# Two hybrid layers: state-space model, attention heads and gated projections

A Trainium2 kernel in Tile, and a series of changes to it. Each change is traced through the code, then its result is given.

The kernel takes 768 tokens in six tiles through a first layer with a state-space part and attention heads, and a second layer with sixteen attention heads. `c.xh` and `c.xl` hold the high and low parts of the activations; `wtile` loads and splits weights, and three products per block accumulate in PSUM. After each weight tile `fill` advances `c.now`, emits the deferred stores that are due and runs one entry of `c.q`, so that scan, attention and normalisation work is interleaved with the matmuls. `store` puts a DMA to DRAM into `c.late`, and `flush` runs the whole queue and then emits every store. The framework places its waits from the accesses in the order in which the code emits them, and it hands a slot on only after all accessors of its tile.

## The inputs

The reference program's inputs, by name, type and shape:

~~~text
x_prompt: float32 [1, 512, 2048]
x_sample: float32 [1, 256, 2048]
even_w_in: float32 [1, 2048, 4608]
even_w_out: float32 [1, 2048, 2048]
ssm_a_re: float32 [1, 2, 64, 64]
ssm_a_im: float32 [1, 2, 64, 64]
ssm_log_dt: float32 [1, 2, 64]
ssm_b_re: float32 [1, 64, 64, 16]
ssm_b_im: float32 [1, 64, 64, 16]
ssm_c_re: float32 [1, 2, 64, 16, 64]
ssm_c_im: float32 [1, 2, 64, 16, 64]
ssm_d: float32 [1, 1024]
ssm_glu_w: float32 [1, 1024, 1024]
ssm_glu_b: float32 [1, 1024]
attn_q_norm: float32 [1, 128]
attn_k_norm: float32 [1, 128]
odd_w_in: float32 [1, 2048, 8192]
odd_w_out: float32 [1, 2048, 2048]
ln_g: float32 [2, 2048]
ln_b: float32 [2, 2048]
~~~

## The kernel

This version passes the check below. Parts that the changes do not touch are left out, as marked.

~~~python
import math
import concourse.bass as bass
from concourse import mybir
F32 = mybir.dt.float32
F32R = mybir.dt.float32r
I32 = mybir.dt.int32
AF = mybir.ActivationFunctionType
ALU = mybir.AluOpType
AX = mybir.AxisListType
class Ctx:
    pass
MAGIC = 12582912.0
SWAP = list(range(16, 32)) + list(range(16))
def exp_dve(nc, pool, x, n, nm):
    v = nc.vector
    t = lambda s: pool.tile([128, n], F32, name=f"{nm}_{s}")
    xc, k, r, h = t("xc"), t("k"), t("r"), t("h")
    v.tensor_scalar(out=xc, in0=x, scalar1=-170.0, scalar2=None, op0=ALU.max)
    v.tensor_scalar(out=k, in0=xc, scalar1=1.4426950408889634, scalar2=MAGIC, op0=ALU.mult, op1=ALU.add)
    v.tensor_scalar(out=k, in0=k, scalar1=MAGIC, scalar2=None, op0=ALU.subtract)
    v.scalar_tensor_tensor(out=r, in0=k, scalar=-0.693359375, in1=xc, op0=ALU.mult, op1=ALU.add)
    v.scalar_tensor_tensor(out=r, in0=k, scalar=2.12194440e-4, in1=r, op0=ALU.mult, op1=ALU.add)
# ... lines 23 to 27 left out
    i1 = pool.tile([128, n], I32, name=f"{nm}_i1")
    i2 = pool.tile([128, n], I32, name=f"{nm}_i2")
# ... lines 30 to 37 left out
def sincos_dve(nc, pool, z, n, nm):
    v = nc.vector
    t = lambda s: pool.tile([128, n], F32, name=f"{nm}_{s}")
# ... lines 41 to 74 left out
def ssm_tables(tc, nat, psp, ident, a_re, a_im, log_dt, std):
    nc = tc.nc
    v = nc.vector
    t = lambda s: nat.tile([128, 64], F32, name=s)
    are, aim = t("are"), t("aim")
    ldt = nat.tile([128, 1], F32, name="ldt")
# ... lines 81 to 89 left out
    pr = nat.tile([128, 9, 64], F32, name="pr")
    pi = nat.tile([128, 9, 64], F32, name="pi")
# ... lines 92 to 109 left out
    for m, n in ((1, 1), (2, 2), (4, 4)):
# ... lines 111 to 113 left out
        w1 = nat.tile([128, n, 64], F32, name=f"pw{m}")
# ... lines 115 to 118 left out
        w2 = nat.tile([128, n, 64], F32, name=f"pv{m}")
# ... lines 120 to 122 left out
    tt = nat.tile([128, 20, 4, 2, 16], F32, name="tt")
# ... lines 124 to 131 left out
    st = nat.tile([128, 8, 20, 2, 8], F32, name="stall")
    def four(j0):
        ps = psp.tile([128, 512], F32, tag="ps", name="ps_st")
        for i in range(4):
            nc.tensor.transpose(ps[:, 128 * i:128 * i + 128], tt[:, j0 + i].rearrange("p h r l -> p (h r l)"), ident)
        for i in range(4):
            src = ps[:, 128 * i:128 * i + 128].rearrange("p (d b g) -> p d b g", d=2, b=8)
            dst = st[:, :, j0 + i].rearrange("p b d g -> p d b g")
            nc.scalar.copy(dst, src)
    store = lambda: nc.sync.dma_start(std.rearrange("b q x -> q b x"), st.rearrange("p b j d g -> p b (j d g)"))
    return [lambda j0=j0: four(j0) for j0 in range(0, 20, 4)] + [store]
class Ssm:
    def __init__(self, c, lng, tab, std, ins):
        self.c, self.lng, self.tab, self.std, self.ins = c, lng, tab, std, ins
        self.s = [Ctx() for _ in range(8)]
        nc = c.nc
        self.dsk = lng.tile([128, 16], F32, name="dsk")
        d_sk = ins["d"]
        for jj in range(4):
            src = d_sk[0].rearrange("(s x) -> x s", x=64)[32 * (jj // 2):32 * (jj // 2) + 32]
            nc.sync.dma_start(self.dsk[32 * jj:32 * jj + 32], src)
    def ps(self, name):
        return self.c.psp.tile([128, 512], F32, tag="ps", name=name)
    def load(self, b):
        nc, s, tab = self.c.nc, self.s[b], self.tab
        s.st = self.lng.tile([128, 20, 2, 8], F32, name="st", bufs=2)
        nc.sync.dma_start(s.st, self.std[b].rearrange("q (j d g) -> q j d g", j=20, d=2))
        s.bst = tab.tile([128, 8, 16], F32, name="bst")
# ... lines 160 to 163 left out
        s.cn = tab.tile([128, 2, 2, 64], F32, name="cnat")
        for r, src in ((0, self.ins["c_re"]), (1, self.ins["c_im"])):
            nc.sync.dma_start(s.cn[:, r], src[0, :, 8 * b:8 * b + 8].rearrange("d g c p -> (g c) d p"))
    def cmat(self, b):
        nc, s, tab = self.c.nc, self.s[b], self.tab
        cp = tab.tile([128, 2, 4, 2, 16], F32, name="cperm")
        for r, sg in ((0, 1.0), (1, -1.0)):
            nc.scalar.mul(cp[:, :, :, r], s.cn[:, r].rearrange("p d (h l) -> p d h l", l=16), sg)
        ps = self.ps("ps_c")
        for d in range(2):
            nc.tensor.transpose(ps[:, 128 * d:128 * d + 128], cp[:, d].rearrange("p h r l -> p (h r l)"), self.c.ident)
        s.cst = tab.tile([128, 2, 8, 16], F32, name="cst")
        nc.scalar.copy(s.cst.rearrange("p d g c -> p (d g c)"), ps[:, 0:256])
    def rotate(self, e, out, st, j, n, x, sx, op, d, gs, tag):
        pt = lambda j: st[:, j:j + n, d, gs].rearrange("p j g -> p g j").unsqueeze(3).to_broadcast([128, 4, n, 16])
        xt = lambda a: a[:, d, gs].unsqueeze(2).to_broadcast([128, 4, n, 16])
        tmp = self.tab.tile([128, 4, 9, 16], F32, tag=tag, name=tag)[:, :, 0:n]
        e.tensor_tensor(out=tmp, in0=pt(9 + j), in1=xt(sx), op=ALU.mult)
        e.tensor_tensor(out=out, in0=pt(j), in1=xt(x), op=ALU.mult)
        e.tensor_tensor(out=out, in0=out, in1=tmp, op=op)
    def inward(self, b):
        nc, s, tab, v = self.c.nc, self.s[b], self.tab, self.c.nc.vector
        st = s.st
        swb = tab.tile([128, 8, 16], F32, name="swb")
        v.stream_shuffle(swb, s.bst, SWAP)
        bb = s.bb = tab.tile([128, 2, 8, 16], F32, name="bb", bufs=2)
        t2 = tab.tile([128, 2, 8, 16], F32, tag="swbb", name="bb2", bufs=1)
# ... lines 191 to 196 left out
        swbb = tab.tile([128, 2, 8, 16], F32, name="swbb", bufs=1)
        v.stream_shuffle(swbb, bb, SWAP)
        s.win = {}
        for d in range(2):
            for hf in range(2):
                win = s.win[d, hf] = tab.tile([128, 4, 8, 16], F32, name="win", bufs=4)
                e, tag = (nc.gpsimd, "tmpg") if d else (v, "tmpv")
                self.rotate(e, win, st, d, 8, bb, swbb, ALU.add, d, slice(4 * hf, 4 * hf + 4), tag)
    def outward(self, b):
        nc, s, tab, v = self.c.nc, self.s[b], self.tab, self.c.nc.vector
        swc = tab.tile([128, 2, 8, 16], F32, name="swc")
        v.stream_shuffle(swc, s.cst, SWAP)
        ca = s.ca = self.lng.tile([128, 2, 8, 9, 16], F32, name="ca", bufs=2)
        for d in range(2):
            for hf in range(2):
                gs = slice(4 * hf, 4 * hf + 4)
                e, tag = (nc.gpsimd, "tmpg") if hf else (v, "tmpv")
                self.rotate(e, ca[:, d, gs], s.st, 0, 9, s.cst, swc, ALU.subtract, d, gs, tag)
    def rows(self, b, u):
        nc, s, c = self.c.nc, self.s[b], self.c
        s.u = u
        def first(hf):
            if hf == 0:
                s.h = self.lng.tile([96, 8, 8, 16], F32, tag="hy", name="uh")
            ps = self.ps("ps_h")
            for i in range(4):
                nc.tensor.transpose(ps[0:96, 128 * i:128 * i + 128], s.u[:, 4 * hf + i::8], c.ident)
            hv = s.h.rearrange("p g s c -> p s g c")
            hv = hv[:, 7:3:-1] if hf == 0 else hv[:, 3::-1]
            nc.scalar.copy(hv, ps[0:96].rearrange("p (i g c) -> p i g c", i=4, g=8))
        def second(hf):
            if hf == 0:
                s.ug = self.lng.tile([128, 8, 96], F32, name="ug", bufs=2)
            ps = self.ps("ps_u")
            for i in range(4):
                nc.tensor.transpose(ps[:, 96 * i:96 * i + 96], s.h[:, 4 * hf + i].rearrange("p s c -> p (s c)"), c.ident[0:96, 0:96])
            nc.scalar.copy(s.ug[:, 4 * hf:4 * hf + 4].rearrange("p g n -> p (g n)"), ps[:, 0:384])
        return [lambda: (first(0), first(1)), lambda: (second(0), second(1))]
    def ends(self, b):
        nc, s, c = self.c.nc, self.s[b], self.c
        wts = {}
        def trans(d, hf):
            ps = self.ps("ps_w")
            for i in range(4):
                nc.tensor.transpose(ps[:, 128 * i:128 * i + 128], s.win[d, hf][:, i].rearrange("p s c -> p (s c)"), c.ident)
            wt = wts[d, hf] = self.tab.tile([128, 4, 128], F32, name="wint", bufs=2)
            nc.scalar.copy(wt.rearrange("p g q -> p (g q)"), ps)
        def mm(d, hf):
            if d == 0 and hf == 0:
                s.xs = self.lng.tile([128, 16, 96], F32, name="xs", bufs=2)
# ... lines 247 to 260 left out
    def lags(self, b):
# ... lines 262 to 274 left out
        kf = self.tab.tile([128, 2, 15, 16], F32, name="kf")
# ... lines 276 to 282 left out
        kd = s.kd = c.kdp.tile([8, 16, 240], F32, name="kd")
# ... lines 284 to 286 left out
    def spread(self, b):
        nc, s = self.c.nc, self.s[b]
        s.m = self.lng.tile([128, 8, 128], F32, name="mtoep")
        for st_ in range(8):
            nc.sync.dma_start(s.m[16 * st_:16 * st_ + 16], s.kd[:, :, 16 * st_:16 * st_ + 128].rearrange("g c x -> c g x"))
    def scan(self, b):
        nc, s, v, tab = self.c.nc, self.s[b], self.c.nc.vector, self.lng
        xs = s.xs
        a8 = tab.tile([128, 2, 16], F32, name="a8")
# ... lines 296 to 298 left out
        for i in range(63):
# ... lines 300 to 303 left out
            sw = tab.tile([128, 16, 2], F32, name="sc_sw", bufs=2)
            p1 = tab.tile([128, 16, 2], F32, name="sc_p1", bufs=2)
            v.stream_shuffle(sw[:, :, 0:n], x0, SWAP)
            v.tensor_tensor(out=p1[:, :, 0:n], in0=x0, in1=a8[:, 0].unsqueeze(2).to_broadcast(bc), op=ALU.mult)
            v.tensor_tensor(out=x1, in0=x1, in1=p1[:, :, 0:n], op=ALU.add)
            v.tensor_tensor(out=sw[:, :, 0:n], in0=sw[:, :, 0:n], in1=a8[:, 1].unsqueeze(2).to_broadcast(bc), op=ALU.mult)
            v.tensor_tensor(out=x1, in0=x1, in1=sw[:, :, 0:n], op=ALU.add)
    def outs(self, b, store):
        nc, s, c, v = self.c.nc, self.s[b], self.c, self.c.nc.vector
        lng = self.lng
        def back():
            s.xb = lng.tile([128, 8, 96], F32, tag="xy", name="xb")
            nc.scalar.copy(s.xb[:, :, 0:64], s.xs[:, 8:16, 63::-1])
            nc.scalar.copy(s.xb[:, :, 64:96], s.xs[:, 8:16, 95:63:-1])
            s.ysb = lng.tile([96, 8, 8, 16], F32, tag="hy", name="ysb")
        def mm(hf):
            ps = self.ps("ps_y")
            for i in range(4):
                g = 4 * hf + i
                o = ps[0:96, 128 * i:128 * i + 128]
                nc.tensor.matmul(o, s.ug[:, g], s.m[:, g], start=True, stop=False)
                nc.tensor.matmul(o, s.xs[:, g], s.ca[:, 0, g, 1:9].rearrange("p j c -> p (j c)"), start=False, stop=False)
                nc.tensor.matmul(o, s.xb[:, g], s.ca[:, 1, g, 0:8].rearrange("p j c -> p (j c)"), start=False, stop=True)
            nc.scalar.copy(s.ysb.rearrange("p t g c -> p g t c")[:, 4 * hf:4 * hf + 4],
                           ps[0:96].rearrange("p (g t c) -> p g t c", g=4, t=8))
        def fin():
            yh = lng.tile([128, 768], F32, tag="uy", name="yh")
# ... lines 331 to 336 left out
            y2 = lng.tile([128, 768], F32, tag="xy", name="y2")
            nc.scalar.activation(out=y2, in_=yh, func=AF.Square, scale=8.0)
            v.tensor_scalar(out=y2, in0=y2, scalar1=0.044715, scalar2=1.0, op0=ALU.mult, op1=ALU.add)
            nc.gpsimd.tensor_tensor(out=y2, in0=y2, in1=yh, op=ALU.mult)
            nc.scalar.activation(out=y2, in_=y2, func=AF.Tanh, scale=8.0 * math.sqrt(2.0 / math.pi))
            v.scalar_tensor_tensor(out=yh, in0=y2, scalar=1.0, in1=yh, op0=ALU.add, op1=ALU.mult)
            store(b, yh)
        return [back, lambda: mm(0), lambda: mm(1), fin]
ALPHA = float(4 ** 0.25)
SQ128 = 128.0 ** 0.5
TOK = 768
HALF = 384
SEQS = ((0, 4), (4, 2))
def split_sb(nc, src, hi, lo, eng=None):
    nc.scalar.copy(hi, src)
    (eng or nc.gpsimd).tensor_tensor(out=lo, in0=src, in1=hi.bitcast(F32), op=ALU.subtract)
def split_ps(nc, src, hi, lo):
    nc.scalar.copy(hi, src)
    nc.vector.tensor_tensor(out=lo, in0=src, in1=hi.bitcast(F32), op=ALU.subtract)
def ps_tile(c, name):
    return c.psp.tile([128, 512], F32, tag="ps", name=name)
def wtile(c, src):
    nc = c.nc
    a, b = src.shape[1], src.shape[2]
    raw = c.wraw.tile([128, 512], F32, tag="wr", name="wr")
    nc.sync.dma_start(raw.rearrange("p (a b) -> p a b", a=a), src)
    hi = c.whi.tile([128, 512], F32R, tag="wh", name="wh")
    lo = c.wlo.tile([128, 512], F32R, tag="wl", name="wl")
    split_sb(nc, raw, hi, lo, c.weng)
    return hi.rearrange("p (a b) -> p a b", a=a), lo.rearrange("p (a b) -> p a b", a=a)
def fill(c, n=1):
    c.now += 1
    settle(c)
    for _ in range(n):
        if c.q:
            c.q.pop(0)()
def nop():
    pass
def flush(c):
    while c.q:
        c.q.pop(0)()
    settle(c, 0)
def store(c, dst, src, wait=1):
    c.late.append((c.now + wait, dst, src))
def settle(c, all_but=None):
    rest = []
    for n, dst, src in c.late:
        if all_but is None and n > c.now:
            rest.append((n, dst, src))
        else:
            c.nc.scalar.dma_start(dst, src)
    c.late = rest
def wf(w, h, f0):
    return w[512 * h:512 * h + 512, f0:f0 + 128].rearrange("(k p) f -> p k f", p=128)
def proj_f(c, cols, nk, apart=False):
    nc = c.nc
    out = [[ps_tile(c, "pa"), ps_tile(c, "pb")] for _ in cols]
    ws = {}
    def run(n, h, halves):
        if (n, h) not in ws:
            ws[n, h] = wtile(c, wf(cols[n][0], h, cols[n][1]))
        hi, lo = ws[n, h]
        for j in range(4):
            k = 4 * h + j
            for i, (wt, xt) in enumerate(((hi, c.xh), (hi, c.xl), (lo, c.xh))):
                for s in halves:
                    nc.tensor.matmul(out[n][s][:, 0:HALF], wt[:, j], xt[k][:, HALF * s:HALF * s + HALF],
                                     start=k == 0 and i == 0, stop=k == nk - 1 and i == 2)
        fill(c)
    if not apart:
        for h in range(nk // 4):
            for n in range(len(cols)):
                run(n, h, (0, 1))
    else:
        for s in range(2):
            for n in range(len(cols)):
                for h in range(nk // 4):
                    run(n, h, (s,))
            flush(c)
    return out
def halves(ps):
    return tuple((p[:, 0:HALF], slice(HALF * s, HALF * s + HALF)) for s, p in enumerate(ps))
def proj_t(c, w, f0, width, kord, toks=range(6), each=None, ws=None):
    ws = {} if ws is None else ws
    nc = c.nc
    per = 512 // width
    banks = [ps_tile(c, f"pt{i}") for i in range((len(toks) + per - 1) // per)]
    view = {t: banks[i // per][:, width * (i % per):width * (i % per) + width] for i, t in enumerate(toks)}
    kk = 512 // width
    n = len(kord)
    for q in range(0, n, kk):
        k0 = kord[q]
        if k0 not in ws:
            ws[k0] = wtile(c, w[128 * k0:128 * (k0 + kk), f0:f0 + width].rearrange("(k p) f -> p k f", p=128))
        hi, lo = ws[k0]
        for j in range(kk):
            k = k0 + j
            first, last = q == 0 and j == 0, q == n - kk and j == kk - 1
            if each:
                each(k)
            for ti, t in enumerate(toks):
                tok = slice(128 * t, 128 * t + 128)
                ends = ti % per == per - 1 or ti == len(toks) - 1
                for i, (xt, wt) in enumerate(((c.xh, hi), (c.xh, lo), (c.xl, hi))):
                    nc.tensor.matmul(view[t], xt[k][:, tok], wt[:, j], start=first and i == 0 and ti % per == 0,
                                     stop=last and i == 2 and ends)
        fill(c)
    return banks, view
def x_blocks(x_p, x_s, cols):
    return ((slice(0, 4), x_p[0, :, cols].rearrange("(t p) f -> p t f", p=128)),
            (slice(4, 6), x_s[0, :, cols].rearrange("(t p) f -> p t f", p=128)))
def load_x(c, pool, x_p, x_s):
    nc = c.nc
    for j in range(8):
        xt = pool.tile([128, 6, 256], F32, tag="xin", name="xin", bufs=3)
        for sl, src in x_blocks(x_p, x_s, slice(256 * j, 256 * j + 256)):
            nc.sync.dma_start(xt[:, sl], src)
        for kk in range(2):
            k = 2 * j + kk
            for t0 in (0, 3):
                ps = ps_tile(c, "ps_x")
                for i in range(3):
                    nc.tensor.transpose(ps[:, 128 * i:128 * i + 128], xt[:, t0 + i, 128 * kk:128 * kk + 128], c.ident)
                tok = slice(128 * t0, 128 * t0 + HALF)
                split_ps(nc, ps[:, 0:HALF], c.xh[k][:, tok], c.xl[k][:, tok])
def qk_tables(c, pool, g_src, scale, cosn, sinn):
    nc = c.nc
    g = pool.tile([128, 128], F32, tag="qkg", name="qkg", bufs=1)
# ... lines 465 to 467 left out
    cg = pool.tile([128, 6, 128], F32, tag="qkc", name="qkc", bufs=1)
    sg = pool.tile([128, 6, 128], F32, tag="qks", name="qks", bufs=1)
# ... lines 470 to 478 left out
def qk_block(c, pool, banks, cg, sg, dst):
    nc = c.nc
    def trans(i, qr):
        pt = ps_tile(c, "ps_q")
        for hd in range(2):
            for tt in range(2):
                o0 = 256 * hd + 128 * tt
                nc.tensor.transpose(pt[:, o0:o0 + 128], qr[:, 2 * tt + hd], c.ident)
        qt = pool.tile([128, 2, 256], F32, tag="qst", name="qst", bufs=2)
        nc.scalar.copy(qt.rearrange("p h n -> p (h n)"), pt)
        for hd in range(2):
            store(c, dst(hd, i), qt[:, hd])
    for i in range(3):
        qn = pool.tile([128, 4, 128], F32, tag="qn", name="qn", bufs=2)
        nc.scalar.copy(qn.rearrange("p a e -> p (a e)"), banks[i])
        sq = pool.tile([128, 4, 128], F32, tag="qsq", name="qsq", bufs=2)
        nc.scalar.activation(out=sq.rearrange("p a e -> p (a e)"), in_=banks[i], func=AF.Square)
        ss = pool.tile([128, 4], F32, tag="qss", name="qss", bufs=3)
# ... lines 497 to 500 left out
        qr = pool.tile([128, 4, 128], F32, tag="qr", name="qr", bufs=2)
# ... lines 502 to 514 left out
def gate(c, ps, out):
    nc = c.nc
    for p, sl in halves(ps):
        nc.scalar.activation(out=out[:, sl], in_=p, func=AF.Tanh, scale=0.5)
        nc.vector.scalar_tensor_tensor(out=out[:, sl], in0=out[:, sl], scalar=1.0, in1=p, op0=ALU.add, op1=ALU.mult)
class Attn:
    def __init__(self, c, pool, table=None):
        self.c, self.pool, self.table = c, pool, table
        self.units, self.n = [], 0
    def add(self, head):
        for t0, nt in SEQS:
            seq = Ctx()
            seq.head, seq.t0, seq.nt = head, t0, nt
            for i in range(nt):
                self.units.append((seq, i))
    def step(self):
        u, n = self.units, self.n
        if n < len(u):
            self.scores(*u[n])
        if 0 <= n - 2 < len(u):
            self.turn(*u[n - 2])
        if 0 <= n - 3 < len(u) and u[n - 3][1] == u[n - 3][0].nt - 1:
            self.values(u[n - 3][0])
        self.n += 1
    def left(self):
        return len(self.units) + 3 - self.n
    def scores(self, seq, i):
# ... lines 542 to 549 left out
        st = pool.tile([128, 4], F32, tag="sst", name="sst", bufs=6)
        p = pool.tile([128, 512], F32, tag="pp", name="pp", bufs=3)[:, 0:nk]
        if self.table is None:
            nc.vector.tensor_reduce(out=st[:, 0:1], in_=s, axis=AX.X, op=ALU.max, negate=True)
            nc.scalar.activation(out=p, in_=s, func=AF.Exp, bias=st[:, 0:1], scale=1.0, accum_out=st[:, 1:2])
        else:
            nc.vector.tensor_tensor_reduce(out=p, in0=s, in1=self.table[:, 384 - 128 * i:384 - 128 * i + nk],
                                           scale=1.0 / SQ128, scalar=-3e38, op0=ALU.add, op1=ALU.max, accum_out=st[:, 0:1])
            nc.vector.tensor_scalar(out=st[:, 0:1], in0=st[:, 0:1], scalar1=-1.0, scalar2=None, op0=ALU.mult)
            nc.scalar.activation(out=p, in_=p, func=AF.Exp, bias=st[:, 0:1], scale=1.0, accum_out=st[:, 1:2])
        nc.vector.reciprocal(out=st[:, 2:3], in_=st[:, 1:2])
        nc.vector.tensor_scalar(out=p, in0=p, scalar1=st[:, 2:3], scalar2=0.5, op0=ALU.mult, op1=ALU.mult)
# ... lines 562 to 564 left out
    def turn(self, seq, i):
        c, nc, pool = self.c, self.c.nc, self.pool
        nt = seq.nt
        if i == 0:
            seq.pt = [pool.tile([128, nt, 128 * nt], F32R, tag=f"pt{x}{nt}", name=f"pt{x}{nt}") for x in "hl"]
        ps = ps_tile(c, "ps_pt")
        for j in range(nt):
            nc.tensor.transpose(ps[:, 128 * j:128 * j + 128], seq.ps[i][:, 128 * j:128 * j + 128], c.ident)
        pv = ps[:, 0:128 * nt].rearrange("p (j q) -> p j q", j=nt)
        split_ps(nc, pv, *(t[:, :, 128 * i:128 * i + 128] for t in seq.pt))
    def values(self, seq):
        c, nc = self.c, self.c.nc
        nt = seq.nt
        o = ps_tile(c, "ps_o")[:, 0:128 * nt]
        ph, pl = seq.pt
        for j in range(nt):
            vh, vl = seq.head.v(seq.t0 + j)
            for x, (a, b) in enumerate(((vh, ph), (vh, pl), (vl, ph))):
                nc.tensor.matmul(o, a, b[:, j], start=j == 0 and x == 0, stop=j == nt - 1 and x == 2)
        seq.head.done(o, seq.t0, nt)
BLOCKS = ((0, 256), (256, 512), (768, 512), (1280, 512), (1792, 256))
PAIRS = ((0, 1), (2, 3), (4, 5))
def out_block(c, view, res, z, stats, c0, width):
    nc = c.nc
    for t, ps in view.items():
        for i in range(width // 256):
            x = c0 + 256 * i
            nc.vector.scalar_tensor_tensor(out=z[:, t, x:x + 256], in0=res[i][:, t], scalar=ALPHA,
                                           in1=ps[:, 256 * i:256 * i + 256], op0=ALU.mult, op1=ALU.add)
            nc.vector.bn_stats(out=stats[:, t, x // 256], in_=z[:, t, x:x + 256])
def row_stats(c, pool, stats, t):
    nc = c.nc
    mv = pool.tile([128, 2], F32, tag="mv", name="mv", bufs=6)
    nc.vector.bn_aggr(out=mv, in_=stats[:, t])
    nc.vector.tensor_scalar(out=mv[:, 1:2], in0=mv[:, 1:2], scalar1=1e-5, scalar2=None, op0=ALU.add)
    nc.gpsimd.tensor_tensor(out=mv[:, 1:2], in0=mv[:, 1:2], in1=c.mhalf[:, 0:1], op=ALU.pow)
    return mv
def hybrid_kernel(tc, x_p, x_s, w_in0, w_out0, a_re, a_im, log_dt, b_re, b_im, c_re, c_im, d_sk, glu_w, glu_b,
# ... lines 603 to 605 left out
    PS, DR = bass.MemoryType.PSUM, bass.MemoryType.DRAM
    with ExitStack() as es:
        pool = lambda n, b, **k: es.enter_context(tc.tile_pool(name=n, bufs=b, **k))
        rpool = lambda n: tc.tile_pool(name=n, bufs=1, side="right")
        c = Ctx()
        c.nc, c.tc, c.q, c.weng = nc, tc, [], nc.gpsimd
        c.late, c.now = [], 0
        const = pool("const", 1)
        actp = pool("act", 1)
        wes = es.enter_context(ExitStack())
        def wpools(n):
            wes.close()
            c.wraw, c.whi, c.wlo = (wes.enter_context(tc.tile_pool(name=a, bufs=b)) for a, b in
                                    (("wraw", 3 if n < 6 else 2), ("whi", n), ("wlo", n)))
        wpools(4)
        c.psp = pool("psp", 8, space=PS)
        dr, c.kdp = pool("dr", 1, space=DR), pool("kdp", 2, space=DR)
        c.xh = [actp.tile([128, TOK], F32R, name=f"xh{k}") for k in range(16)]
        c.xl = [actp.tile([128, TOK], F32R, name=f"xl{k}") for k in range(16)]
        std = dr.tile([8, 128, 320], F32, name="std")
        yd = dr.tile([8, 128, TOK], F32, name="yd")
        qd = dr.tile([8, 128, TOK], F32, name="qd")
        kd = dr.tile([2, 128, TOK], F32, name="kd2")
        vd = dr.tile([2, 128, 6, 128], F32, name="vd")
        gd = dr.tile([16, 128, TOK], F32, name="gd")
        ad = dr.tile([8, 128, TOK], F32, name="ad")
        nd = dr.tile([128, 6, 2048], F32, name="nd")
        md = dr.tile([16, 128, TOK], F32, name="md")
        c.ident = const.tile([128, 128], F32, name="ident")
        nc.sync.dma_start(c.ident, c_ident)
        c.eye = const.tile([128, 16], F32, name="eye")
        c.mhalf = const.tile([128, 4], F32, name="mhalf")
        gbh = const.tile([128, 8], F32, name="gbh")
        lgT = const.tile([128, 16], F32, name="lgT")
        lbT = const.tile([128, 16], F32, name="lbT")
        w0 = w_in0[0]
        with rpool("nat") as nat:
            load_x(c, nat, x_p, x_s)
            nc.gpsimd.memset(c.mhalf, -0.5)
            nc.sync.dma_start(c.eye, c_eye)
            nc.sync.dma_start(gbh, glu_b[0].rearrange("(k p) -> p k", p=128))
            nc.scalar.mul(gbh, gbh, 0.5)
            nc.sync.dma_start(lgT, ln_g[0].rearrange("(k p) -> p k", p=128))
            nc.sync.dma_start(lbT, ln_b[0].rearrange("(k p) -> p k", p=128))
            c.q += ssm_tables(tc, nat, c.psp, c.ident, a_re, a_im, log_dt, std)
            start = proj_f(c, [(w0, 0), (w0, 3584)], 16)
            flush(c)
        with rpool("lng") as lng:
            def gate_tile(f, ps):
                g = lng.tile([128, TOK], F32, tag="gt", name="gt", bufs=2)
                gate(c, ps, g)
                store(c, gd[f], g)
            def store_y(b, y):
                store(c, yd[b], y)
            with rpool("tab") as tab:
                ssm = Ssm(c, lng, tab, std, dict(b_re=b_re, b_im=b_im, c_re=c_re, c_im=c_im, d=d_sk))
# ... lines 662 to 665 left out
                for b in range(8):
                    ps = start if b == 0 else proj_f(c, [(w0, 128 * b)], 16)
                    u = lng.tile([128, TOK], F32, tag="u", name="u")
                    for p, sl in halves(ps[0]):
# ... lines 670 to 673 left out
                    if b < 7:
                        ssm.load(b + 1)
                        c.q.append(lambda b=b: (ssm.lags(b), ssm.inward(b + 1), ssm.scan(b)))
                    else:
                        c.q.append(lambda b=b: (ssm.lags(b), ssm.scan(b)))
                    if b:
                        o = ssm.outs(b - 1, store_y)
                        c.q += [lambda o=o: (o[0](), o[1]()), o[2], o[3]]
                    c.q.append(lambda b=b: (ssm.spread(b), b < 7 and (ssm.cmat(b + 1), ssm.outward(b + 1))))
                    if b:
                        gate_tile(8 + b, proj_f(c, [(w0, 3584 + 128 * b)], 16)[0])
# ... lines 685 to 688 left out
            with rpool("qkp") as qp:
                cosn = qp.tile([128, 6, 64], F32, name="cosn")
                sinn = qp.tile([128, 6, 64], F32, name="sinn")
# ... lines 692 to 694 left out
                banks, _ = proj_t(c, w0, 3072, 256, range(16))
                qk_block(c, qp, banks, cg, sg, lambda hd, i: kd[hd, :, 256 * i:256 * i + 256])
                cg, sg = qk_tables(c, qp, qn_g, 1.0, cosn, sinn)
                banks, _ = proj_t(c, w0, 3328, 256, range(16))
                for i in range(3):
                    vt = qp.tile([128, 512], F32, tag="qn", name="vt", bufs=2)
# ... lines 701 to 709 left out
        def load_split(pool, src, hi, lo, bufs, eng=None):
            raw = pool.tile([128, TOK], F32, tag="ld", name="ld", bufs=bufs)
            nc.sync.dma_start(raw, src)
            split_sb(nc, raw, hi, lo, eng)
        with rpool("pb") as pb:
            pair = lambda tag, bufs: [pb.tile([128, TOK], F32R, tag=tag + x, name=tag + x, bufs=bufs) for x in "hl"]
            kvs = {}
            def load_kv(kv):
                k, v = pair("k", 2), pair("v", 2)
                load_split(pb, kd[kv], *k, 3)
                load_split(pb, vd[kv].rearrange("p t f -> p (t f)"), *v, 3)
                kvs[kv] = k, v
            class Head0:
                def __init__(self, h):
                    self.h, self.kv = h, h // 4
                def load(self):
                    self.qq = pair("q", 2)
                    load_split(pb, qd[self.h], *self.qq, 3)
                def q(self):
                    if not hasattr(self, "qq"):
                        self.load()
                    return self.qq
                def k(self):
                    return kvs[self.kv][0]
                def v(self, t):
                    return [a[:, 128 * t:128 * t + 128] for a in kvs[self.kv][1]]
                def done(self, o, t0, nt):
                    if t0 == 0:
                        self.g = pb.tile([128, TOK], F32, tag="gl", name="gl", bufs=1)
                        nc.sync.dma_start(self.g, gd[8 + self.h])
                        self.mx = pb.tile([128, TOK], F32, tag="mx", name="mx", bufs=1)
                    tok = slice(128 * t0, 128 * (t0 + nt))
                    nc.vector.tensor_tensor(out=self.mx[:, tok], in0=o, in1=self.g[:, tok], op=ALU.mult)
                    split_sb(nc, self.mx[:, tok], c.xh[8 + self.h][:, tok], c.xl[8 + self.h][:, tok])
            att = Attn(c, pb)
            heads = [Head0(h) for h in range(8)]
            load_kv(0)
            heads[0].load()
            for k in range(8):
                load_split(pb, yd[k], c.xh[k], c.xl[k], 3, nc.vector if k % 2 else None)
            for h in heads:
                att.add(h)
            def step():
                n = att.n
                if n % 6 == 1 and n // 6 + 1 < 8:
                    heads[n // 6 + 1].load()
                if n == 13:
                    load_kv(1)
                att.step()
            nst = att.left()
            c.q += [lambda: (step(), step(), step())] * (nst // 3)
            fill(c, 1)
            for f in range(8):
                ps = proj_f(c, [(glu_w[0], 128 * f)], 8)[0]
                g = pb.tile([128, TOK], F32, tag="g2", name="g2", bufs=1)
                nc.sync.dma_start(g, gd[f])
                y = pb.tile([128, TOK], F32, tag="y2", name="y2", bufs=1)
                nc.sync.dma_start(y, yd[f])
                th = pb.tile([128, TOK], F32, tag="th", name="th", bufs=1)
                for p, sl in halves(ps):
                    nc.scalar.activation(out=th[:, sl], in_=p, func=AF.Tanh, bias=gbh[:, f:f + 1], scale=2.0)
                nc.vector.scalar_tensor_tensor(out=y, in0=th, scalar=1.0, in1=y, op0=ALU.add, op1=ALU.mult)
                nc.gpsimd.tensor_tensor(out=y, in0=y, in1=g, op=ALU.mult)
                store(c, ad[f], y)
            flush(c)
            while att.left() > 0:
                step()
            for k in range(8):
                load_split(pb, ad[k], c.xh[k], c.xl[k], 3, nc.vector if k % 2 else None)
        wpools(8)
        c.weng = nc.vector
        korder = [8, 9, 10, 11, 12, 13, 14, 15, 0, 1, 2, 3, 4, 5, 6, 7]
        with rpool("po") as po:
            z = po.tile([128, 6, 2048], F32, name="z")
            stats = po.tile([128, 6, 8, 6], F32, name="stats")
            def turn0(t):
                mv = row_stats(c, po, stats, t)
                nc.vector.tensor_scalar(out=z[:, t], in0=z[:, t], scalar1=mv[:, 0:1], scalar2=mv[:, 1:2],
                                        op0=ALU.subtract, op1=ALU.mult)
                tok = slice(128 * t, 128 * t + 128)
                def four(k0):
                    ps = ps_tile(c, "ps_n")
                    for i in range(4):
                        nc.tensor.transpose(ps[:, 128 * i:128 * i + 128], z[:, t, 128 * (k0 + i):128 * (k0 + i) + 128], c.ident)
                    for i in range(4):
                        k = k0 + i
                        tmp = po.tile([128, 128], F32, tag="tln", name="tln", bufs=8)
                        p = ps[:, 128 * i:128 * i + 128]
                        nc.scalar.activation(out=c.xh[k][:, tok], in_=p, func=AF.Identity,
                                             scale=lgT[:, k:k + 1], bias=lbT[:, k:k + 1])
                        nc.vector.tensor_scalar(out=tmp, in0=p, scalar1=lgT[:, k:k + 1], scalar2=lbT[:, k:k + 1],
                                                op0=ALU.mult, op1=ALU.add)
                        (nc.gpsimd if i % 2 else nc.vector).tensor_tensor(
                            out=c.xl[k][:, tok], in0=tmp, in1=c.xh[k][:, tok].bitcast(F32), op=ALU.subtract)
                c.q.extend([nop] * 2 + [lambda k0=k0: four(k0) for k0 in range(0, 16, 4)])
                store(c, nd[:, t], z[:, t])
            def residual0(x):
                res = po.tile([128, 6, 256], F32, tag="res", name="res", bufs=3)
                for sl, src in x_blocks(x_p, x_s, slice(x, x + 256)):
                    nc.sync.dma_start(res[:, sl], src)
                return res
            for c0, width in BLOCKS:
                res = [residual0(x) for x in range(c0, c0 + width, 256)]
                if c0 + width < 2048:
                    _, view = proj_t(c, w_out0[0], c0, width, korder)
                    out_block(c, view, res, z, stats, c0, width)
                else:
                    ws = {}
                    for toks in PAIRS:
                        _, view = proj_t(c, w_out0[0], c0, width, korder, toks, ws=ws)
                        out_block(c, view, res, z, stats, c0, width)
                        for t in toks:
                            turn0(t)
            w1 = w_in1[0]
            first = proj_f(c, [(w1, 0), (w1, 2048)], 16, apart=True)
        wpools(4)
        with rpool("pc") as pc:
            cos1 = pc.tile([32, TOK], F32, name="cos1")
            sin1 = pc.tile([32, TOK], F32, name="sin1")
            nc.sync.dma_start(cos1, c_rope1[0])
            nc.sync.dma_start(sin1, c_rope1[1])
            mixt = pc.tile([128, 896], F32, name="mixt")
            nc.sync.dma_start(mixt, c_mix)
            att = Attn(c, pc, mixt)
            def qk(ps, tag):
                t = pc.tile([128, TOK], F32, tag="raw", name="raw", bufs=2)
                for p, sl in halves(ps):
                    nc.scalar.copy(t[:, sl], p)
                sh = pc.tile([32, TOK], F32, tag="sh", name="sh", bufs=1)
                nc.vector.stream_shuffle(sh, t[0:32], SWAP)
                nc.gpsimd.tensor_tensor(out=sh, in0=sh, in1=sin1, op=ALU.mult)
                nc.vector.tensor_tensor(out=t[0:32], in0=t[0:32], in1=cos1, op=ALU.mult)
                nc.vector.tensor_tensor(out=t[0:32], in0=t[0:32], in1=sh, op=ALU.add)
                r = [pc.tile([128, TOK], F32R, tag=tag + x, name=tag + x) for x in "hl"]
                split_sb(nc, t, *r)
                return r
            class Head1:
                def __init__(self, h):
                    self.h = h
                def q(self):
                    return self.qq
                def k(self):
                    return self.kk
                def v(self, t):
                    return [a[:, t] for a in self.vv]
                def done(self, o, t0, nt):
                    if t0 == 0:
                        self.o = pc.tile([128, TOK], F32, tag="o1", name="o1", bufs=2)
                    nc.scalar.copy(self.o[:, 128 * t0:128 * (t0 + nt)], o)
                def finish(self):
                    nc.gpsimd.tensor_tensor(out=self.o, in0=self.o, in1=self.g, op=ALU.mult)
                    if self.h < 15:
                        store(c, md[self.h], self.o)
                    else:
                        split_sb(nc, self.o, c.xh[15], c.xl[15])
            for hp in range(8):
                pair_ = [Head1(2 * hp), Head1(2 * hp + 1)]
                if hp == 0:
                    pair_[0].qq, pair_[0].kk = qk(first[0], "q"), qk(first[1], "k")
                banks, view = proj_t(c, w1, 4096 + 256 * hp, 256, range(16))
                for i, hd in enumerate(pair_):
                    hd.vv = [pc.tile([128, 6, 128], F32R, tag=f"v{i}{x}", name=f"v{i}{x}") for x in "hl"]
                    for b in range(3):
                        src = banks[b].rearrange("p (t f) -> p t f", t=2)[:, :, 128 * i:128 * i + 128]
                        split_ps(nc, src, *(a[:, 2 * b:2 * b + 2] for a in hd.vv))
                for hd in pair_:
                    h = hd.h
# ... lines 877 to 881 left out
                    flush(c)
                    c.q += [nop, nop] + [att.step] * (6 if not last else att.left())
                    if h:
                        c.q.insert(6, prev.finish)
                    if last:
                        c.q.append(hd.finish)
                    pg = proj_f(c, [(w1, 6144 + 128 * h)], 16)[0]
                    hd.g = pc.tile([128, TOK], F32, tag="g1", name="g1", bufs=2)
                    gate(c, pg, hd.g)
                    prev = hd
            def mix_in(k):
                if k < 15:
                    load_split(pc, md[k], c.xh[k], c.xl[k], 2, nc.vector)
            c.weng = nc.gpsimd
            for k in range(3):
                mix_in(k)
            def each(k):
                mix_in(k + 3)
                if k == 14:
                    flush(c)
# ... lines 902 to 904 left out
        with rpool("pd") as pd:
            z = pd.tile([128, 6, 2048], F32, name="z1")
            stats = pd.tile([128, 6, 8, 6], F32, name="stats1")
            def residual1(x):
                cols = slice(x, x + 256)
                res = pd.tile([128, 6, 256], F32, tag="res", name="res1", bufs=2)
                nc.sync.dma_start(res, nd[:, :, cols])
                lg = pd.tile([128, 256], F32, tag="lgb", name="lgb", bufs=1)
                lb = pd.tile([128, 256], F32, tag="lbb", name="lbb", bufs=1)
                nc.sync.dma_start(lg, ln_g[0:1, cols].to_broadcast([128, 256]))
                nc.sync.dma_start(lb, ln_b[0:1, cols].to_broadcast([128, 256]))
                bc = lambda a: a.unsqueeze(1).to_broadcast([128, 6, 256])
                nc.gpsimd.tensor_tensor(out=res, in0=res, in1=bc(lg), op=ALU.mult)
                nc.vector.tensor_tensor(out=res, in0=res, in1=bc(lb), op=ALU.add)
                return res
            lg1 = pd.tile([128, 2048], F32, name="lg1")
            lb1 = pd.tile([128, 2048], F32, name="lb1")
            def turn1(t):
                mv = row_stats(c, pd, stats, t)
                dst = out_p[0, 128 * t:128 * t + 128] if t < 4 else out_s[0, 128 * (t - 4):128 * (t - 4) + 128]
                n = 1408
                a, b = slice(0, n), slice(n, 2048)
                nc.vector.tensor_scalar(out=z[:, t, b], in0=z[:, t, b], scalar1=mv[:, 0:1], scalar2=mv[:, 1:2],
                                        op0=ALU.subtract, op1=ALU.mult)
                nc.gpsimd.tensor_tensor(out=z[:, t, b], in0=z[:, t, b], in1=lg1[:, b], op=ALU.mult)
                nc.gpsimd.tensor_tensor(out=z[:, t, b], in0=z[:, t, b], in1=lb1[:, b], op=ALU.add)
                nc.vector.scalar_tensor_tensor(out=z[:, t, a], in0=z[:, t, a], scalar=mv[:, 0:1], in1=lg1[:, a],
                                               op0=ALU.subtract, op1=ALU.mult)
                nc.vector.scalar_tensor_tensor(out=z[:, t, a], in0=z[:, t, a], scalar=mv[:, 1:2], in1=lb1[:, a],
                                               op0=ALU.mult, op1=ALU.add)
                store(c, dst[:, a], z[:, t, a])
                store(c, dst[:, b], z[:, t, b])
            res = [residual1(0)]
            out_block(c, view, res, z, stats, *BLOCKS[0])
# ... lines 939 to 952 left out
_INS = ["x_prompt", "x_sample", "even_w_in", "even_w_out", "ssm_a_re", "ssm_a_im", "ssm_log_dt", "ssm_b_re", "ssm_b_im",
        "ssm_c_re", "ssm_c_im", "ssm_d", "ssm_glu_w", "ssm_glu_b", "attn_q_norm", "attn_k_norm", "odd_w_in", "odd_w_out",
        "ln_g", "ln_b"]
_OUTS = [((1, 512, 2048), "float32"), ((1, 256, 2048), "float32")]
def constants():
# ... lines 958 to 960 left out
    def angles(pos, dims, theta):
        inv = (np.float64(theta) ** (-np.arange(0, dims, 2) / dims)).astype(f32)
        return (pos.astype(f32)[:, None] * inv[None, :]).astype(np.float64)
# ... lines 964 to 970 left out
    return {"c_ident": np.eye(128, dtype=f32), "c_eye": np.tile(np.eye(16, dtype=f32), (8, 1)),
            "c_rope0": rope0, "c_rope1": rope1, "c_mix": mix}
def kernel(**inputs):
# ... lines 974 to 979 left out
    for name, a in [(n, inputs[n]) for n in _INS] + list(constants().items()):
        a = _np.ascontiguousarray(a)
        arrays[f"in_{name}_dram"] = a
        args.append(nc.dram_tensor(f"in_{name}_dram", a.shape, mybir.dt.from_np(a.dtype), kind="ExternalInput").ap())
    for i, (shape, dtype) in enumerate(_OUTS):
        dt = mybir.dt.from_np(_np.dtype(dtype))
        args.append(nc.dram_tensor(f"out_{i}_dram", shape, dt, kind="ExternalOutput").ap())
# ... lines 987 to 991 left out
~~~

## The check

Each version is built for the chip and then run in the instruction-level simulator with its race detector on. The run must end, and the outputs must be finite and agree with the reference within bounds. A version can fail by a data race (a PSUM bank conflict among them), a semaphore race, a deadlock, NaN or inf, wrong values, a read of memory that it has not written, or a refusal by the build. The simulator fills memory that was never written with NaN and refuses most reads of bytes that still belong to an earlier tile. Tile gives a tile its slot at its first write; tiles of one tag take their slots in the order in which the code first writes them, while other ready work may be reordered; a deadlock over slots is found when the kernel is built.

## Change 1, to the kernel above

This one passes the check and is taken as given; some later changes start from it.

~~~diff
--- before.py
+++ after.py
@@ -376,15 +376,15 @@
     while c.q:
         c.q.pop(0)()
     settle(c, 0)
-def store(c, dst, src, wait=1):
-    c.late.append((c.now + wait, dst, src))
+def store(c, dst, src, wait=3, eng=None):
+    c.late.append((c.now + wait, dst, src, eng or c.nc.sync))
 def settle(c, all_but=None):
     rest = []
-    for n, dst, src in c.late:
+    for n, dst, src, eng in c.late:
         if all_but is None and n > c.now:
-            rest.append((n, dst, src))
+            rest.append((n, dst, src, eng))
         else:
-            c.nc.scalar.dma_start(dst, src)
+            eng.dma_start(dst, src)
     c.late = rest
 def wf(w, h, f0):
     return w[512 * h:512 * h + 512, f0:f0 + 128].rearrange("(k p) f -> p k f", p=128)
@@ -620,8 +620,8 @@
         wpools(4)
         c.psp = pool("psp", 8, space=PS)
         dr, c.kdp = pool("dr", 1, space=DR), pool("kdp", 2, space=DR)
-        c.xh = [actp.tile([128, TOK], F32R, name=f"xh{k}") for k in range(16)]
-        c.xl = [actp.tile([128, TOK], F32R, name=f"xl{k}") for k in range(16)]
+        xh, xl = actp.tile([128, 16, TOK], F32R, name="xh"), actp.tile([128, 16, TOK], F32R, name="xl")
+        c.xh, c.xl = ([a[:, k] for k in range(16)] for a in (xh, xl))
         std = dr.tile([8, 128, 320], F32, name="std")
         yd = dr.tile([8, 128, TOK], F32, name="yd")
         qd = dr.tile([8, 128, TOK], F32, name="qd")
@@ -786,6 +786,7 @@
                 mv = row_stats(c, po, stats, t)
                 nc.vector.tensor_scalar(out=z[:, t], in0=z[:, t], scalar1=mv[:, 0:1], scalar2=mv[:, 1:2],
                                         op0=ALU.subtract, op1=ALU.mult)
+                store(c, nd[:, t], z[:, t], 3)
                 tok = slice(128 * t, 128 * t + 128)
                 def four(k0):
                     ps = ps_tile(c, "ps_n")
@@ -859,7 +860,7 @@
                 def finish(self):
                     nc.gpsimd.tensor_tensor(out=self.o, in0=self.o, in1=self.g, op=ALU.mult)
                     if self.h < 15:
-                        store(c, md[self.h], self.o)
+                        store(c, md[self.h], self.o, 0)
                     else:
                         split_sb(nc, self.o, c.xh[15], c.xl[15])
             for hp in range(8):
~~~

## Change 2, on top of change 1

~~~diff
--- before.py
+++ after.py
@@ -792,18 +792,24 @@
                     ps = ps_tile(c, "ps_n")
                     for i in range(4):
                         nc.tensor.transpose(ps[:, 128 * i:128 * i + 128], z[:, t, 128 * (k0 + i):128 * (k0 + i) + 128], c.ident)
+                    p = ps.rearrange("p (k n) -> p k n", k=4)
+                    tmp = po.tile([128, 4, 128], F32, tag="tln", name="tln", bufs=2)
+                    up = lambda a: a[:, k0:k0 + 4].unsqueeze(2).to_broadcast([128, 4, 128])
+                    nc.vector.tensor_tensor(out=tmp, in0=p, in1=up(lgT), op=ALU.mult)
+                    nc.gpsimd.tensor_tensor(out=tmp, in0=tmp, in1=up(lbT), op=ALU.add)
                     for i in range(4):
                         k = k0 + i
-                        tmp = po.tile([128, 128], F32, tag="tln", name="tln", bufs=8)
-                        p = ps[:, 128 * i:128 * i + 128]
-                        nc.scalar.activation(out=c.xh[k][:, tok], in_=p, func=AF.Identity,
+                        nc.scalar.activation(out=c.xh[k][:, tok], in_=p[:, i], func=AF.Identity,
                                              scale=lgT[:, k:k + 1], bias=lbT[:, k:k + 1])
-                        nc.vector.tensor_scalar(out=tmp, in0=p, scalar1=lgT[:, k:k + 1], scalar2=lbT[:, k:k + 1],
-                                                op0=ALU.mult, op1=ALU.add)
-                        (nc.gpsimd if i % 2 else nc.vector).tensor_tensor(
-                            out=c.xl[k][:, tok], in0=tmp, in1=c.xh[k][:, tok].bitcast(F32), op=ALU.subtract)
-                c.q.extend([nop] * 2 + [lambda k0=k0: four(k0) for k0 in range(0, 16, 4)])
-                store(c, nd[:, t], z[:, t])
+                    rest(lambda: nc.vector.tensor_tensor(out=xl[:, k0:k0 + 4, tok], in0=tmp,
+                                                         in1=xh[:, k0:k0 + 4, tok].bitcast(F32), op=ALU.subtract))
+                c.q += [lambda k0=k0: four(k0) for k0 in range(0, 16, 4)]
+            left = []
+            def rest(f=None):
+                if left:
+                    left.pop()()
+                if f:
+                    left.append(f)
             def residual0(x):
                 res = po.tile([128, 6, 256], F32, tag="res", name="res", bufs=3)
                 for sl, src in x_blocks(x_p, x_s, slice(x, x + 256)):
@@ -816,11 +822,13 @@
                     out_block(c, view, res, z, stats, c0, width)
                 else:
                     ws = {}
-                    for toks in PAIRS:
+                    for toks in ((0, 1, 2), (3, 4), (5,)):
                         _, view = proj_t(c, w_out0[0], c0, width, korder, toks, ws=ws)
                         out_block(c, view, res, z, stats, c0, width)
+                        c.q += [nop] * 2
                         for t in toks:
                             turn0(t)
+                        c.q.append(rest)
             w1 = w_in1[0]
             first = proj_f(c, [(w1, 0), (w1, 2048)], 16, apart=True)
         wpools(4)
~~~

The change computes `tmp` for four blocks at once, defers each `xl` subtraction through `rest`, drops the later `nd` store, and regroups the last block's token tiles as three, two and one. Two things are to be checked: whether every subtraction held in `left` is emitted before `proj_f` reads that part of `xl`, and whether each `tmp` keeps its slot until its deferred subtraction has read it.

After group `(0, 1, 2)` the queue holds two `nop`, twelve `four` and one `rest`: 15 entries. The next `proj_t` makes eight fills and leaves 7; group `(3, 4)` adds 11. The third `proj_t` takes those 7, the `rest` included, and one `nop`, leaving 10; group `(5,)` adds 7, which makes 17. So every subtraction for tiles 0 to 2 is emitted before pass `s` 0 of `proj_f` reads tokens 0 to 383. Its eight fills and its `flush(c)` run all 17 entries, the last `rest` included, before pass 1 reads tokens 384 to 767.

`tmp` has tag `tln` with `bufs=2`. A `four` writes its own `tmp` and then calls `rest`, which emits the previous subtraction; two tiles are live at most. The third `tmp` takes a slot after the first subtraction, which stands earlier in the code, as do the writes of the `tmp` and `xh` that it reads. Each lambda closes over the `k0` and `tmp` of its own call. The remaining `nd` store runs once for each of the six `t`.

Verdict: it passes the check.

Result: the version passed the check.

## Change 3, on top of change 2

~~~diff
--- before.py
+++ after.py
@@ -868,7 +868,7 @@
                 def finish(self):
                     nc.gpsimd.tensor_tensor(out=self.o, in0=self.o, in1=self.g, op=ALU.mult)
                     if self.h < 15:
-                        store(c, md[self.h], self.o, 0)
+                        store(c, md[self.h], self.o)
                     else:
                         split_sb(nc, self.o, c.xh[15], c.xl[15])
             for hp in range(8):
~~~

The change lets the `md` store in `Head1.finish` use the default delay of three fills in place of zero. Two things are to be checked: whether each `md[k]`, up to `md[14]`, has its store emitted before `mix_in(k)` emits the load of it, and whether the two `o1` slots are released in time for the `done` calls of later heads.

`c.q.insert(6, prev.finish)` puts `finish` of head h − 1 into the queue of head h, and the next head's `flush(c)` empties both `c.q` and `c.late`. So `md[0]` to `md[13]` are emitted before the last head fills its queue. That queue begins with two `nop`, four `att.step` and then `finish` of head 14. The gate's `proj_f` makes four fills, so `finish` runs in the third fill of the output projection, and its store falls due in the sixth.

With the width of `BLOCKS[0]`, 256, `proj_t` fills once per two blocks. `each` runs in ascending `k`, so `each(11)` comes after five fills and calls `mix_in(14)`. The load of `md[14]` is emitted while its store still sits in `c.late`; `flush(c)` follows only at `k == 14`. With no earlier writer the load has no write to wait for and reads unwritten memory.

The `o1` slots are not at fault: head 15 first writes its tile in step 96, and the store of head 13 has left by the flush ahead of that queue.

Verdict: it produces NaN or inf.

Result: the version produced NaN or inf.

~~~text
NonfiniteError: md_87 has 98304 nan elements, 100%
~~~

## Change 4, on top of change 1

~~~diff
--- before.py
+++ after.py
@@ -620,8 +620,8 @@
         wpools(4)
         c.psp = pool("psp", 8, space=PS)
         dr, c.kdp = pool("dr", 1, space=DR), pool("kdp", 2, space=DR)
-        xh, xl = actp.tile([128, 16, TOK], F32R, name="xh"), actp.tile([128, 16, TOK], F32R, name="xl")
-        c.xh, c.xl = ([a[:, k] for k in range(16)] for a in (xh, xl))
+        c.xh = [actp.tile([128, TOK], F32R, name=f"xh{k}") for k in range(16)]
+        c.xl = [actp.tile([128, TOK], F32R, name=f"xl{k}") for k in range(16)]
         std = dr.tile([8, 128, 320], F32, name="std")
         yd = dr.tile([8, 128, TOK], F32, name="yd")
         qd = dr.tile([8, 128, TOK], F32, name="qd")
@@ -860,7 +860,7 @@
                 def finish(self):
                     nc.gpsimd.tensor_tensor(out=self.o, in0=self.o, in1=self.g, op=ALU.mult)
                     if self.h < 15:
-                        store(c, md[self.h], self.o, 0)
+                        store(c, md[self.h], self.o)
                     else:
                         split_sb(nc, self.o, c.xh[15], c.xl[15])
             for hp in range(8):
~~~

The change makes `c.xh` and `c.xl` lists of sixteen separate tiles again and gives the `md` store in `Head1.finish` the default delay of three fills. Two things are to be checked: whether every remaining access to these operands goes through `c.xh[k]` and `c.xl[k]`, and whether each `md[k]`, up to `md[14]`, has its store emitted before `mix_in(k)` emits the load of it.

`proj_f` and `proj_t` read `xt[k]`, `load_x` and `four` write `c.xh[k][:, tok]` and `c.xl[k][:, tok]`, `done` uses index `8 + self.h`, and `finish` uses `c.xh[15]`. All these index the list first. The bare names `xh` and `xl` stood only in the two lines that are replaced, so the sixteen separate tiles serve every printed access.

`finish` of head 14 is inserted at index 6 of the last head's queue, behind two `nop` and four `att.step`. Counted from that head's `flush(c)`, it runs in fill 7, and with three fills of delay `settle` emits its store in fill 10. Fills 1 to 4 belong to the gate's `proj_f`. The output projection, 256 wide as `BLOCKS[0]` requires, fills after every second block.

`each` goes up through `k`, and `each(11)` calls `mix_in(14)` after blocks 0 to 9 have made fills 5 to 9. The load of `md[14]` is thus emitted one fill before its store. The framework sees no earlier write to wait for, the DMA copies unwritten memory, and the NaN would enter `c.xh[14]` and `c.xl[14]`.

Verdict: it produces NaN or inf.

Result: the version produced NaN or inf.

~~~text
NonfiniteError: md_117 has 98304 nan elements, 100%
~~~
